# A change to a kernel

A Trainium2 kernel in Tile for eight cores. Each change is traced through the code before it is run; then its result is given, and at the end why.

## The inputs

From the reference program:

~~~python
D_MODEL = 1024
BATCH = 1
SEQ = 256
DEPTH = 1
MEM_LEN = 256
NSA_HEAD_DIM = 64
NSA_WIDTH = D_MODEL // 2
NSA_HEADS = NSA_WIDTH // NSA_HEAD_DIM
NSA_KV_GROUPS = 2
NSA_Q_PER_KV = NSA_HEADS // NSA_KV_GROUPS
CMP_BLOCK = 32
CMP_STRIDE = 16
CMP_HIDDEN = 2 * NSA_HEAD_DIM
SLC_BLOCK = 64
SLC_TOPN = 16
SLC_QBLOCK = 64
WIN = 512
WIN_QBLOCK = 128
FORCE_SCORE = 1e4
HG_DK = 128
HG_DV = HG_DK
HG_HEADS = (D_MODEL - NSA_WIDTH) // HG_DK
HG_CHUNK = 64
XA_HEADS = 4
XA_HEAD_DIM = D_MODEL // XA_HEADS
PEER_HEADS = 8
PEER_NKEYS = 128
PEER_N_EXPERTS = PEER_NKEYS * PEER_NKEYS
PEER_DKEY = 128
PEER_TOPK = 16
PEER_TOKEN_BLOCK = 128
IN_SPLITS = (NSA_WIDTH,) + (NSA_KV_GROUPS * NSA_HEAD_DIM,) * 6 + (NSA_HEADS * 3,) + (HG_HEADS * HG_DK, HG_HEADS * HG_DK, HG_HEADS * HG_DV, HG_HEADS * HG_DV)
IN_COLS = sum(IN_SPLITS)
LN_EPS = 1e-5
NEG_INF = -1e30
DEEPNORM_ALPHA = (2.0 * DEPTH) ** 0.25
DEEPNORM_BETA = (8.0 * DEPTH) ** -0.25
_drawn_inputs = setup_float32
def setup_float32(seed: int = 0) -> dict:
    key = jax.random.key(0)
    ks = jax.random.split(key, 18)
    def nrm(k, shape, scale):
        return jax.random.normal(k, shape, jnp.float32) * scale
    D = D_MODEL
    return {
        'x': nrm(ks[0], (BATCH, SEQ, D), 1.0),
        'mem': nrm(ks[1], (BATCH, MEM_LEN, D), 1.0),
        'w_in': nrm(ks[2], (DEPTH, D, IN_COLS), D ** -0.5),
        'cmp_pos': nrm(ks[3], (DEPTH, 2, CMP_BLOCK, NSA_HEAD_DIM), 0.1),
        'cmp_w1': nrm(ks[4], (DEPTH, 2, CMP_BLOCK * NSA_HEAD_DIM, CMP_HIDDEN), (CMP_BLOCK * NSA_HEAD_DIM) ** -0.5),
        'cmp_w2': nrm(ks[5], (DEPTH, 2, CMP_HIDDEN, NSA_HEAD_DIM), CMP_HIDDEN ** -0.5),
        'hgrn_lb_logits': nrm(ks[6], (DEPTH + 1, HG_HEADS, HG_DK), 0.5),
        'hgrn_norm_w': 1.0 + nrm(ks[7], (DEPTH, HG_HEADS, HG_DV), 0.02),
        'w_out': nrm(ks[8], (DEPTH, D, D), D ** -0.5 * DEEPNORM_BETA),
        'xa_wq': nrm(ks[9], (DEPTH, D, D), D ** -0.5),
        'xa_wkv': nrm(ks[10], (DEPTH, D, 2 * D), D ** -0.5),
        'xa_wo': nrm(ks[11], (DEPTH, D, D), D ** -0.5 * DEEPNORM_BETA),
        'peer_wq': nrm(ks[12], (DEPTH, D, PEER_HEADS * PEER_DKEY), D ** -0.5),
        'peer_subkeys': nrm(ks[13], (DEPTH, PEER_HEADS, 2, PEER_NKEYS, PEER_DKEY // 2), (PEER_DKEY // 2) ** -0.5),
        'peer_down': nrm(ks[14], (DEPTH, PEER_N_EXPERTS, D), D ** -0.5),
        'peer_up': nrm(ks[15], (DEPTH, PEER_N_EXPERTS, D), DEEPNORM_BETA),
        'ln_g': 1.0 + nrm(ks[16], (DEPTH, 3, D), 0.02),
        'ln_b': nrm(ks[17], (DEPTH, 3, D), 0.02),
    }
def setup_float32(seed=0):
    import zlib
    import numpy as np
    out = dict(_drawn_inputs(seed))
    spreads = {}
    factors = {'hgrn_norm_w': 3.239}
    for name, (base, spread) in spreads.items():
        noise = np.random.default_rng([zlib.crc32(name.encode()), seed]).standard_normal(out[name].shape)
        drawn = base * np.exp(spread * noise) if base else spread * noise
        out[name] = jnp.asarray(drawn.astype(out[name].dtype))
    for name, factor in factors.items():
        out[name] = (out[name] * factor).astype(out[name].dtype)
    return out
def setup_inputs():
    return {k: jnp.asarray(v).astype(jnp.bfloat16) for k, v in setup_float32(0).items()}
~~~

## The kernel

This version passes the check below. Parts that the changes do not touch are left out, as marked.

~~~python
import numpy as np
import concourse.bass as bass
import concourse.tile as tile
from concourse import mybir
from concourse.kernels.custom_comms.mesh import (
    tile_mesh_allgather_device,
    tile_mesh_alltoall_device,
)
AX = ("core_a", "core_b", "hbm")
F32 = mybir.dt.float32
BF = mybir.dt.bfloat16
U32 = mybir.dt.uint32
ACT = mybir.ActivationFunctionType
OP = mybir.AluOpType
XX = mybir.AxisListType.X
GROUPS = [list(range(8))]
ALPHA = 2.0 ** 0.25
EPS = 1e-5
NEG = -1e30
DBG = []
def input_shard_spec():
    return {
        "cmp_pos": (None, "core_b", None, None),
        "cmp_w1": (None, "core_b", None, "hbm"),
        "cmp_w2": (None, "core_b", "hbm", None),
        "peer_down": (None, AX, None),
        "peer_up": (None, AX, None),
    }
def _bf16(a):
    import ml_dtypes
    return np.ascontiguousarray(a).astype(ml_dtypes.bfloat16)
def _consts():
    i = np.arange(128)
# ... lines 34 to 44 left out
    for L in range(1, 8):
        B = 1 << L
        lv[:, L, :] = (s // B == t // B) & (s % B < B // 2) & (t % B >= B // 2)
    st = np.zeros((16, 16))
    st[:] = np.array([16 * a if a < 1 else 16 + 8 * (a - 1) if a < 4 else 40 + 4 * (a - 4) for a in range(16)])[:, None]
    ak = np.broadcast_to(np.arange(16)[:, None], (16, 16))
    tb = np.broadcast_to(np.concatenate([st.reshape(-1), ak.reshape(-1)])[None], (128, 512))
    cf = np.zeros((8, 128, 24), np.float32)
    for c in range(8):
        g, kv, half = c // 4, (c // 2) % 2, c % 2
        cf[c, :, 0] = half
        cf[c, :, 1] = 1.0 - half
        cf[c, :, 2] = (1.0 / 16.0) if c < 4 else 0.0
        cf[c, :, 3] = 0.0 if c < 4 else 1.0
        cf[c, :, 4] = (i >= 31).astype(np.float32)
        cf[c, :, 5] = 1.0
# ... lines 61 to 63 left out
    lt = np.concatenate([lv.reshape(128, 1024), tb], axis=1)
    return _bf16(cb), _bf16(lt), cf
def kernel(tc, ins, outs):
    nc = tc.nc
    V, A, T, G = nc.vector, nc.scalar, nc.tensor, nc.gpsimd
    def dbg(name, ap, dt=None):
        if name in DBG:
            shp = list(ap.shape)
            d = nc.dram_tensor("dbg_" + name, shp, ap.dtype)
            nc.sync.dma_start(out=d[tuple(slice(None) for _ in shp)], in_=ap)
    cb_np, lt_np, cf_np = _consts()
    cb_d = nc.inline_tensor(cb_np, name="cst_cb")
# ... lines 76 to 81 left out
    cst = es.enter_context(tc.tile_pool(name="cst", bufs=1))
    wl = es.enter_context(tc.tile_pool(name="wl", bufs=1))
    sm = es.enter_context(tc.tile_pool(name="sm", bufs=1))
    psA = es.enter_context(tc.tile_pool(name="psA", bufs=4, space=bass.MemoryType.PSUM))
    psB = es.enter_context(tc.tile_pool(name="psB", bufs=2, space=bass.MemoryType.PSUM))
    psC = es.enter_context(tc.tile_pool(name="psC", bufs=2, space=bass.MemoryType.PSUM))
    dep = lambda a, b: tc.add_manual_dep(
        a.ins, b.ins.name, mybir.DependencyInfo(mybir.DependencyClass.Sync, mybir.DependencyReason.DATA), reason="order"
    )
    def bank(name, shape, dt=F32):
        return psA.tile(shape, dt, name=name, tag="g")
    def bankB(name, shape, dt=F32):
        return psB.tile(shape, dt, name=name, tag="b")
    def bankC(name, shape, dt=F32):
        return psC.tile(shape, dt, name=name, tag="c")
    A.preload_act_table_set("natural_log_exp_and_others")
    cb = cst.tile([128, 286], BF, name="cb")
    cf = cst.tile([128, 24], F32, name="cf")
    ones = cst.tile([128, 128], BF, name="ones")
    iota_it = cst.tile([128, 128, 8], BF, name="iota_it")
    lt = cst.tile([128, 1536], BF, name="lt")
# ... lines 103 to 105 left out
    eps = cst.tile([128, 1], F32, name="eps")
# ... lines 107 to 109 left out
    big = es.enter_context(tc.tile_pool(name="big", bufs=1))
    stg = es.enter_context(tc.tile_pool(name="stg", bufs=7))
    NDOWN, E1_, E2_, E3_ = 6, 4, 10, 12
    dT = big.tile([128, 16, 8, 128], BF, name="dT", tag="dT")
    xs_pool = tc.tile_pool(name="early", bufs=1)
# ... lines 115 to 119 left out
    xs = ep.tile([128, 2, 1024], BF, name="xs", tag="xs")
    lbl = ep.tile([128, 2], BF, name="lbl")
    nc.sync.dma_start(out=cb[:], in_=cb_d[:, :])
    for tt in range(2):
        nc.sync.dma_start(out=xs[:, tt, :], in_=x[tt * 128 : (tt + 1) * 128, :])
    pid = nc.sync.partition_id()
    g4 = pid // 4
    hh = pid // 2
    wA = ep.tile([128, 8, 128], BF, name="wA")
    wC2 = ep.tile([128, 8, 2, 64], BF, name="wC2")
    wq2 = ep.tile([128, 8, 2, 64], BF, name="wq2")
    wV = ep.tile([128, 8, 131], BF, name="wV")
    w1 = ep.tile([128, 16, 64], BF, name="w1")
    w2 = ep.tile([64, 64], BF, name="w2")
    pos = ep.tile([16, 128], BF, name="pos")
    wF = ep.tile([128, 8, 128], BF, name="wF")
    wIG = ep.tile([128, 8, 256], BF, name="wIG")
    wQ = ep.tile([128, 8, 128], BF, name="wQ")
    nrm = ep.tile([128, 128], BF, name="nrm")
    mem = ep.tile([128, 2, 1024], BF, name="mem", tag="xs")
    wkv = ep.tile([128, 8, 512], BF, name="wkv")
    lnr = cst.tile([48, 128], BF, name="lnr")
    sk = cst.tile([128, 16, 64], BF, name="sk")
    w_out = wl.tile([128, 8, 1024], BF, name="w_out", tag="w_out")
    wq = wl.tile([128, 8, 256], BF, name="wq")
    wo = wl.tile([128, 2, 1024], BF, name="wo")
    pwq = wl.tile([128, 8, 1024], BF, name="pwq", tag="pwq")
    def ld(dst, col, n, src=None, eng=None):
        return (eng or nc.sync).dma_start(out=dst, in_=(w_in if src is None else src)[:, :, bass.ds(col, n)])
    ld(wF[:], hh * 128 + 1816, 128)
    nc.sync.dma_start(
        out=lbl[:], in_=ins["hgrn_lb_logits"][:, bass.ds(hh, 1), :].rearrange("l h d -> d (l h)")
    )
# ... lines 153 to 158 left out
    ld(wC2[:, :, 0, :], (hh - g4 * 2) * 128 + g4 * 64 + 512, 64)
    nc.sync.dma_start(out=pos[:], in_=ins["cmp_pos"][0, 0].rearrange("(i two) d -> i (two d)", two=2))
    nc.sync.dma_start(out=cf[:], in_=cf_d[bass.ds(pid, 1), :, :].rearrange("o p f -> (o p) f"))
    nc.sync.dma_start(out=w1[:], in_=ins["cmp_w1"][0, 0].rearrange("(r p) c -> p r c", p=128))
    ld(wQ[:], hh * 128 + 1304, 128)
    nc.sync.dma_start(out=w2[:], in_=ins["cmp_w2"][0, 0])
    ld(wq2[:, :, 0, :], pid * 64, 64)
    ld(wA[:, :, 0:64], g4 * 64 + 768, 64)
    ld(wA[:, :, 64:128], g4 * 64 + 1024, 64)
    ld(wV[:, :, 128:131], pid * 3 + 1280, 3)
    nc.sync.dma_start(out=lt[:, 0:1024], in_=lt_d[:, 0:1024])
    ld(wIG[:, :, 0:128], hh * 128 + 2328, 128)
    nc.sync.dma_start(
        out=nrm[:], in_=ins["hgrn_norm_w"][0, bass.ds(hh, 1), :].to_broadcast([128, 128])
    )
    nc.sync.dma_start(out=lnr[0:24, :], in_=ins["ln_g"][0].rearrange("l (k p) -> (l k) p", p=128))
    nc.sync.dma_start(out=lnr[24:48, :], in_=ins["ln_b"][0].rearrange("l (k p) -> (l k) p", p=128))
    gates = {}
    gates["cs"] = ld(wIG[:, :, 128:256], hh * 128 + 2840, 128)
    ld(wV[:, :, 0:64], g4 * 64 + 896, 64)
    ld(wV[:, :, 64:128], g4 * 64 + 1152, 64)
    wosrc = ins["w_out"][0].rearrange("(k p) c -> p k c", p=128)
    for i in (2, 3, 0, 1):
        nc.sync.dma_start(out=w_out[:, 2 * i : 2 * i + 2, :], in_=wosrc[:, 2 * i : 2 * i + 2, :])
    wkvs = ins["xa_wkv"][0].rearrange("(k p) c -> p k c", p=128)
    gates["hg"] = nc.sync.dma_start(out=mem[:], in_=ins["mem"][0].rearrange("(k p) d -> p k d", p=128))
    gates["e1"] = ld(wkv[:, :, 256:512], hh * 256 + 1024, 256, wkvs)
    ld(wkv[:, :, 0:256], hh * 256, 256, wkvs)
    ld(wq[:], hh * 256, 256, ins["xa_wq"][0].rearrange("(k p) c -> p k c", p=128))
    gates["x1"] = nc.sync.dma_start(
        out=wo[:], in_=ins["xa_wo"][0].rearrange("(k p) c -> p k c", p=128)[:, bass.ds(hh * 2, 2), :]
    )
    nc.sync.dma_start(out=sk[:], in_=ins["peer_subkeys"][0].rearrange("h c n d -> n (h c) d"))
    pws = ins["peer_wq"][0].rearrange("(k p) c -> p k c", p=128)
    pwl = [
        nc.sync.dma_start(out=pwq[:, 2 * i : 2 * i + 2, :], in_=pws[:, 2 * i : 2 * i + 2, :]) for i in range(4)
    ]
    dsrc = ins["peer_down"][0].rearrange("(e p) d -> p e d", p=128)
    usrc = ins["peer_up"][0].rearrange("(e p) d -> p e d", p=128)
    wz = cst.tile([128, 512], BF, name="wz")
    V.memset(wz[:], 0.0)
    V.memset(ones[:], 1.0)
    V.memset(eps[:], EPS)
    zero = ep.tile([128, 128], F32, name="zero")
    cs = ep.tile([64, 8, 32], F32, name="cs")
    cr = ep.tile([64, 8, 32], F32, name="cr")
    sndH = ep.tile([128, 8, 32], BF, name="sndH")
    sndN = ep.tile([128, 8, 32], BF, name="sndN")
    rcvH = cst.tile([128, 8, 32], BF, name="rcvH")
    rcvN = cst.tile([128, 8, 32], BF, name="rcvN")
    snd2 = ep.tile([128, 8, 8, 32], BF, name="snd2")
    rcv2 = ep.tile([128, 8, 8, 32], BF, name="rcv2")
    G.memset(cs[:], 0.0)
    G.memset(sndH[:], 0.0)
    def warm(n, cols=512):
        for _ in range(n):
            pw = bankC("warm", [128, 512])
            T.matmul(pw[:, 0:cols], lhsT=wz[:, 0:128], rhs=wz[:, 0:cols], start=True, stop=True)
    warm(4)
    xT = ep.tile([128, 8, 256], BF, name="xT", tag="xT")
    for tt in range(2):
        for kh in range(2):
            pt = bank("pt_x", [128, 4, 128], BF)
            for k in range(4):
                k_ = kh * 4 + k
                T.transpose(pt[:, k, :], xs[:, tt, k_ * 128 : (k_ + 1) * 128], ident)
            (A.copy if kh == 0 else V.tensor_copy)(xT[:, kh * 4 : kh * 4 + 4, tt * 128 : (tt + 1) * 128], pt[:])
    own = bass.ds(tth * 128, 128)
    G.tensor_copy(wC2[:, :, 1, :], wC2[:, :, 0, :])
    lb = ep.tile([128, 6], F32, name="lb")
# ... lines 229 to 233 left out
    fe = ep.tile([128, 2, 128], F32, name="fe")
    l1 = ep.tile([128, 2, 128], F32, name="l1")
    l2 = ep.tile([128, 2, 128], F32, name="l2")
    lk = ep.tile([128, 2, 128], F32, name="lk")
    kk = ep.tile([128, 128], F32, name="kk")
    bb = ep.tile([128, 2, 128], F32, name="bb")
    one1 = ep.tile([128, 1], F32, name="one1")
    V.memset(one1[:], 1.0)
    def decay(u):
        A.activation(l1[:, u], fe[:, u], ACT.Ln, scale=lb[:, 1:2], bias=one1[:])
        A.activation(l2[:, u], fe[:, u], ACT.Ln, bias=one1[:])
    def mm8(out, lhsT, rhs):
        for k in range(8):
            T.matmul(out, lhsT=lhsT(k), rhs=rhs(k), start=k == 0, stop=k == 7)
    pso1 = bank("ps_f1", [128, 128])
    mm8(pso1[:], lambda k: wF[:, k, :], lambda k: xT[:, k, own])
    A.activation(fe[:, 1], pso1[:], ACT.Exp, scale=-1.0)
    V.tensor_scalar_min(fe[:, 1], fe[:, 1], 1.0e30)
    decay(1)
    pso0 = bankB("ps_f0", [128, 128])
    mm8(pso0[:], lambda k: wF[:, k, :], lambda k: xT[:, k, 0:128])
    pt = bank("pt_pos", [128, 16], BF)
    T.transpose(pt[:], pos[:], ident[0:16, 0:16])
    posT = ep.tile([128, 2, 8], BF, name="posT")
    psc_ = bank("ps_c", [128, 16, 8, 2])
    mm8(psc_[:].rearrange("p m i r -> p (m i r)"), lambda k: wC2[:, k].rearrange("p a c -> p (a c)"), lambda k: xT[:, k, :])
    A.copy(posT[:], pt[:].rearrange("p (a i) -> p a i", a=2))
    A.activation(lb[:, 3:4], lb[:, 2:3], ACT.Ln)
    V.tensor_tensor_scan(bb[:, 1], l1[:, 1], l2[:, 1], 0.0, OP.add, OP.subtract)
# ... lines 263 to 265 left out
    cbuf = ep.tile([128, 2, 16, 8], BF, name="cbuf")
    for r in range(2):
# ... lines 268 to 271 left out
        )
    psq = bank("ps_hq", [128, 128])
    mm8(psq[:], lambda k: wQ[:, k, :], lambda k: xT[:, k, own])
    qh = ep.tile([128, 128], F32, name="qh")
    A.copy(qh[:], psq[:])
    bo = bb[:, 1]
    D = ep.tile([128, 4, 128], F32, name="D")
    D2 = ep.tile([128, 3, 128], F32, name="D2")
    Ee = ep.tile([128, 7, 128], F32, name="Ee")
    sel = ep.tile([128, 7, 128], F32, name="sel")
    qk = ep.tile([128, 7, 128], BF, name="qk")
    qk0 = ep.tile([128, 3, 128], BF, name="qk0")
    eb = ep.tile([128, 128], F32, name="eb")
    def sel_part(levels, which):
        for L in levels:
            B = 1 << L
            sv = sel[:, L - 1, :].rearrange("p (n b) -> p n b", b=B)
            src = (qh if which else kk)[:].rearrange("p (n b) -> p n b", b=B)
            hf = slice(B // 2, B) if which else slice(0, B // 2)
            G.tensor_copy(sv[:, :, hf], src[:, :, hf])
    def levels_D(E, dst, lo, hi):
        for L in range(lo, hi):
            B = 1 << L
            nb = 128 // B
            bv = bo.rearrange("p (n b) -> p n b", b=B)
            Dv = dst[:, L - lo, :].rearrange("p (n b) -> p n b", b=B)
            mid = bv[:, :, B // 2 - 1 : B // 2].to_broadcast([128, nb, B // 2])
            E.tensor_tensor(Dv[:, :, 0 : B // 2], mid, bv[:, :, 0 : B // 2], OP.subtract)
            E.tensor_tensor(Dv[:, :, B // 2 : B], bv[:, :, B // 2 : B], mid, OP.subtract)
# ... lines 301 to 306 left out
    sel_part((1, 2, 3), 1)
    psh = bank("ps_h", [64, 15])
    for j in range(16):
        a, i = j // 8, j % 8
        T.matmul(psh[:], lhsT=w1[:, j, :], rhs=cbuf[:, a, a : a + 15, i], start=j == 0, stop=j == 15)
    hsq = ep.tile([64, 15], F32, name="hsq")
    hx = ep.tile([64, 15], F32, name="hx")
    hg = ep.tile([64, 15], BF, name="hg")
# ... lines 315 to 326 left out
    qT = ep.tile([128, 256], BF, name="qT")
    kT = ep.tile([128, 256], BF, name="kT")
    psq_ = bank("ps_q", [128, 256])
    mm8(psq_[:], lambda k: wq2[:, k].rearrange("p a c -> p (a c)"), lambda k: xT[:, k, :])
    A.mul(qT[:], psq_[:], 0.125)
    pso = bank("ps_co", [64, 15])
    T.matmul(pso[:], lhsT=w2[:], rhs=hg[:], start=True, stop=True)
    V.tensor_tensor(qk[:, 3:7, :], Ee[:, 3:7, :], sel[:, 3:7, :], OP.mult)
# ... lines 335 to 346 left out
    kpb = ep.tile([128, 128], BF, name="kpb")
# ... lines 348 to 353 left out
    def pat_mm(levels):
        pat = bankC("pat", [128, 4, 128])
        for j, L in enumerate(levels):
            if L:
                T.matmul(pat[:, j, :], lhsT=qk[:, L - 1, :], rhs=qk[:, L - 1, :], start=True, stop=True)
            else:
                T.matmul(pat[:, j, :], lhsT=qk0[:, 1, :], rhs=qk0[:, 0, :], start=True, stop=True)
        return pat
    atT = ep.tile([128, 8, 128], BF, name="atT")
    atT2 = ep.tile([128, 4, 128], BF, name="atT2")
# ... lines 364 to 367 left out
    pt = bankB("pt_kp", [128, 128], BF)
    T.transpose(pt[:], kpb[:], ident)
    kpT = ep.tile([128, 128], BF, name="kpT")
    A.copy(kpT[:], pt[:])
    nm = ep.tile([128, 2, 3], F32, name="nm")
    ssum = ep.tile([128, 2, 2], F32, name="ssum")
    coef = ep.tile([128, 2, 2], F32, name="coef")
    ssc = ep.tile([128, 2], F32, name="ssc")
    coc = ep.tile([128, 2], F32, name="coc")
    pN = {
        (qt, ty): ep.tile([128, 128 * (qt + 1)], BF, name=f"pN{qt}{ty}") for qt in range(2) for ty in range(2)
    }
    pC = ep.tile([128, 2, 15], BF, name="pC")
    sps = {}
    def scores(qt, ty):
        nk = 128 * (qt + 1)
        pr = slice(64 * ty, 64 * ty + 64)
        s = sps[qt, ty] = bank("ps_s", [128, 256])
        T.matmul(s[:, 0:nk], lhsT=qT[pr, qt * 128 : (qt + 1) * 128], rhs=kT[pr, 0:nk], start=True, stop=False)
        T.matmul(s[:, nk - 128 : nk], lhsT=ident, rhs=causal, start=False, stop=True)
    def smax(qt, ty):
        nk = 128 * (qt + 1)
        s = sps[qt, ty]
        V.tensor_reduce(nm[:, qt, 1 + ty : 2 + ty], s[:, 0:nk], axis=XX, op=OP.max, negate=True)
        A.activation(
            pN[qt, ty][:], s[:, 0:nk], ACT.Exp, bias=nm[:, qt, 1 + ty : 2 + ty], accum_out=ssum[:, qt, ty : ty + 1],
        )
# ... lines 395 to 403 left out
    iN = ep.tile([128, 2, 128], BF, name="iN")
# ... lines 405 to 410 left out
    gex = ep.tile([128, 2, 3], F32, name="gex")
    A.activation(gex[:], psgt[:], ACT.Exp, scale=-1.0)
    A.copy(iN[:], psi[:])
    ck = ep.tile([64, 32], F32, name="ck")
    V.tensor_reduce(ck[:], cr[:].rearrange("p r f -> p f r"), axis=XX, op=OP.add)
    ckb = ep.tile([64, 32], BF, name="ckb")
# ... lines 417 to 429 left out
    psg = bankC("ps_g", [128, 128])
    mm8(psg[:], lambda k: xT[:, k, own], lambda k: wIG[:, k, 128:256])
    V.tensor_reduce(nm[:, :, 0], sc[:], axis=XX, op=OP.max, negate=True)
    for qt in range(2):
        A.activation(pC[:, qt, :], sc[:, qt, :], ACT.Exp, bias=nm[:, qt, 0:1], accum_out=ssc[:, qt : qt + 1])
    sg = ep.tile([128, 128], F32, name="sg")
    sgg = ep.tile([128, 128], F32, name="sgg")
    A.activation(sg[:], psg[:], ACT.Exp, scale=-1.0)
    order = []
    blk = 0
    pTp = bank("pt_p", [128, 6, 128], BF)
    for qt, ty in ((1, 0), (1, 1), (0, 0), (0, 1)):
        V.tensor_scalar_mul(pN[qt, ty][:], pN[qt, ty][:], coef[:, qt, ty : ty + 1])
        for kt in range(qt + 1):
            T.transpose(pTp[:, blk, :], pN[qt, ty][:, kt * 128 : (kt + 1) * 128], ident)
            order.append((qt, ty, kt, blk))
            blk += 1
    V.tensor_tensor(atT2[:], pat2[:], lv[:, 0:4, :], OP.mult)
    S0 = ep.tile([128, 128], BF, name="S0")
# ... lines 449 to 453 left out
    pTs = ep.tile([128, 6, 128], BF, name="pTs")
    A.copy(pTs[:], pTp[:])
    pso_ = bankB("ps_ho", [128, 128])
    for j, L in enumerate((4, 5, 6, 7)):
        T.matmul(pso_[:], lhsT=atT[:, L, :], rhs=iN[:, 1, :], start=j == 0, stop=False)
# ... lines 459 to 461 left out
    vN = ep.tile([128, 2, 2, 2, 64], BF, name="vN")
    psv = bank("ps_v", [128, 2, 128])
    for tt in range(2):
        mm8(psv[:, tt], lambda k: xT[:, k, tt * 128 : (tt + 1) * 128], lambda k: wV[:, k, 0:128])
    hs_ = ep.tile([128, 2], F32, name="hs_")
    hjunk = ep.tile([128, 128], F32, name="hjunk")
# ... lines 468 to 472 left out
    V.tensor_tensor(sgg[:], psg[:], nrm[:], OP.mult)
    pTc = bankC("pt_c", [15, 2, 128], BF)
    for qt in range(2):
        V.tensor_scalar_mul(pC[:, qt, :], pC[:, qt, :], coc[:, qt : qt + 1])
        T.transpose(pTc[:, qt, :], pC[:, qt, :], ident)
    V.tensor_tensor(sgg[:], sgg[:], sg[:], OP.mult)
    oh = ep.tile([128, 128], BF, name="oh")
    V.scalar_tensor_tensor(oh[:], pso_[:], hs_[:, 1:2], sgg[:], OP.mult, OP.mult)
    pt = bank("pt_oh", [128, 128], BF)
    T.transpose(pt[:], oh[:], ident)
    dep(gates["hg"], A.copy(sndH[:, bass.ds(ath * 4, 4), :], pt[:].rearrange("p (s t) -> p s t", s=4)))
    tile_mesh_alltoall_device(tc, rcvH[:], sndH[:], replica_groups=GROUPS, stream="hg")
    vc = ep.tile([15, 2, 64], BF, name="vc")
    pCs = ep.tile([15, 2, 128], BF, name="pCs")
# ... lines 487 to 491 left out
    V.tensor_copy(pCs[:], pTc[:])
    oN = bank("ps_oN", [128, 256])
    for qt in range(2):
        q = slice(qt * 128, qt * 128 + 128)
# ... lines 496 to 503 left out
    tile_mesh_alltoall_device(tc, rcvN[:], sndN[:], replica_groups=GROUPS, stream="nsa")
    pt = bankB("pt_ln", [128, 48], BF)
    T.transpose(pt[:], lnr[:], ident[0:48, 0:48])
    lng = cst.tile([128, 6, 8, 32], F32, name="lng")
    lngs = cst.tile([128, 48], F32, name="lngs")
    V.tensor_copy(lngs[:], pt[:])
    G.tensor_copy(lng[:].rearrange("p l k t -> p (l k) t"), lngs[:].unsqueeze(2).to_broadcast([128, 48, 32]))
    xres = cst.tile([128, 8, 32], BF, name="xres")
# ... lines 512 to 514 left out
    memT = ep.tile([128, 8, 256], BF, name="memT", tag="xT")
    def mem_T(tt):
        pt = bankB("pt_m", [128, 8, 128], BF)
        for k in range(8):
            T.transpose(pt[:, k, :], mem[:, tt, k * 128 : (k + 1) * 128], ident)
        return A.copy(memT[:, :, tt * 128 : (tt + 1) * 128], pt[:])
    kvk = cst.tile([128, 2, 256], BF, name="kvk")
    kvv = cst.tile([128, 2, 256], BF, name="kvv")
    def mem_k(d2):
        ps = bankC("ps_mk", [128, 256])
        for k in range(8):
            T.matmul(ps[:], lhsT=wkv[:, k, d2 * 128 : (d2 + 1) * 128], rhs=memT[:, k, :], start=k == 0, stop=k == 7)
        return lambda: A.mul(kvk[:, d2, :], ps[:], 1.0 / 16)
    def mem_v(mt):
        ps = bankC("ps_mv", [128, 256])
        for k in range(8):
            T.matmul(ps[:], lhsT=memT[:, k, mt * 128 : (mt + 1) * 128], rhs=wkv[:, k, 256:512], start=k == 0, stop=k == 7)
        V.tensor_copy(kvv[:, mt, :], ps[:])
    hN = cst.tile([128, 4, 32], BF, name="hN")
    pwo = bank("ps_wo", [128, 8, 32])
    T.matmul(pwo[:].rearrange("p k t -> p (k t)"), lhsT=wz[:, 0:128], rhs=wz[:, 0:256], start=True, stop=False)
    for k in range(4):
        for ct in range(8):
            T.matmul(
                pwo[:, ct, :], lhsT=w_out[:, 4 + k, ct * 128 : ct * 128 + 128],
                rhs=rcvH[:, bass.ds(tt4 + 2 * k, 1), :].rearrange("p o t -> p (o t)"), start=False, stop=False,
            )
    warm(3)
    dep(gates["e1"], V.tensor_tensor(hN[:], rcvN[:, 0::2], rcvN[:, 1::2], OP.add))
    for k in range(4):
        for ct in range(8):
            T.matmul(
                pwo[:, ct, :], lhsT=w_out[:, k, ct * 128 : ct * 128 + 128], rhs=hN[:, k, :], start=False, stop=k == 3 and ct == 7
            )
    skT = cst.tile([128, 8, 128], BF, name="skT")
    def sk_T():
        pt = bankB("pt_sk", [128, 8, 128], BF)
        for h in range(8):
            T.transpose(pt[:, h, :], sk[:, 2 * h : 2 * h + 2, :].rearrange("p a d -> p (a d)"), ident)
        A.copy(skT[:], pt[:])
    dl = []
    dw = []
    def down_ld(e):
        if e < 8:
            if not dw:
                dw.append(wl.tile([128, 8, 1024], BF, name="dw", tag="w_out"))
            dst = dw[0][:, e, :]
        else:
            dst = stg.tile([128, 1024], BF, name="dst", tag="dst")[:]
        dl.append((nc.sync.dma_start(out=dst, in_=dsrc[:, e, :]), dst))
    dps = {}
    def down_T(e):
        pt = dps[e] = (bank if e == 5 else bankC if e in (1, 3) else bankB)("pt_d", [128, 8, 128], BF)
        for k in range(8):
            T.transpose(pt[:, k, :], dl[e][1][:, k * 128 : (k + 1) * 128], ident)
    def down_E(e, eng=None):
        (eng or A.copy)(dT[:, e], dps.pop(e)[:])
    def layer_norm(acc, res, li, outs_, n=32, steps=False, bg=lambda: None):
        sh = [128, 8, n]
        nm_ = "_%d" % n
        y = sm.tile(sh, F32, name="ln_y", tag="ln_y" + nm_)
        yb = sm.tile([128, 8, 2, n], BF, name="ln_yb", tag="ln_yb" + nm_)
        gm = sm.tile(sh, F32, name="ln_gm", tag="ln_gm" + nm_)
        m2 = sm.tile([128, n], F32, name="ln_m2", tag="ln_m2" + nm_)
        var = sm.tile([128, n], F32, name="ln_v", tag="ln_v" + nm_)
# ... lines 580 to 584 left out
        yield
        st = bank("ps_ln", [128, 2, n])
        for k in range(8):
            T.matmul(
                st[:].rearrange("p a t -> p (a t)"), lhsT=ones[:], rhs=yb[:, k].rearrange("p a t -> p (a t)"),
                start=k == 0, stop=k == 7,
            )
        bg()
        A.activation(m2[:], st[:, 0], ACT.Square, scale=1.0 / 1024)
        V.scalar_tensor_tensor(var[:], st[:, 1], 1.0 / 1024, m2[:], OP.mult, OP.subtract)
# ... lines 595 to 602 left out
        yield [eng.tensor_tensor(o, y[:], bw, OP.add) for eng, o in outs_]
    def ln_now(*a, **k):
        return list(layer_norm(*a, **k))[-1]
    x1f = cst.tile([128, 8, 32], F32, name="x1f")
    x1 = cst.tile([128, 8, 32], BF, name="x1")
    x1a = ep.tile([128, 8, 8, 32], BF, name="x1a")
    ln_now(pwo[:], xres[:], 0, ((V, x1[:]), (V, x1f[:])))
    dbg("x1", x1[:])
    tile_mesh_allgather_device(
# ... lines 612 to 614 left out
    mem_T(0)
    dep(gates["x1"], mem_T(1))
    mem_v(0)
    mem_v(1)
    mem_k(0)()
    mem_k(1)()
    qx = cst.tile([128, 2, 128], BF, name="qx")
    psx = bank("ps_xq", [128, 2, 128])
    for d2 in range(2):
        for k in range(8):
            T.matmul(
                psx[:, d2].rearrange("p (r t) -> p r t", r=4), lhsT=wq[:, k, d2 * 128 : (d2 + 1) * 128],
                rhs=x1a[:, bass.ds(tth * 4, 4), k, :], start=k == 0, stop=k == 7,
            )
    V.tensor_copy(qx[:], psx[:])
    warm(1)
    s_ = bank("ps_xs", [128, 256])
    for d2 in range(2):
        T.matmul(s_[:], lhsT=qx[:, d2, :], rhs=kvk[:, d2, :], start=d2 == 0, stop=d2 == 1)
    xst = cst.tile([128, 4], F32, name="xst")
    V.tensor_reduce(xst[:, 0:1], s_[:], axis=XX, op=OP.max, negate=True)
    px = cst.tile([128, 256], BF, name="px")
# ... lines 637 to 639 left out
    sk_T()
    warm(2)
    pt = bank("pt_px", [128, 2, 128], BF)
    for mt in range(2):
        T.transpose(pt[:, mt, :], px[:, mt * 128 : (mt + 1) * 128], ident)
    pxT = cst.tile([128, 2, 128], BF, name="pxT")
    V.tensor_copy(pxT[:], pt[:])
    warm(1)
    pxo = bank("ps_xo", [128, 2, 128])
    for d2 in range(2):
        for mt in range(2):
# ... lines 651 to 653 left out
            )
    warm(1)
    ox = cst.tile([128, 2, 128], BF, name="ox")
    V.tensor_copy(ox[:], pxo[:])
    for half in range(2):
        ps = bankC("ps_xwo", [128, 4, 128])
        for c4 in range(4):
            ct = half * 4 + c4
            for d2 in range(2):
                T.matmul(
                    ps[:, c4, :], lhsT=wo[:, d2, ct * 128 : (ct + 1) * 128], rhs=ox[:, d2, :],
                    start=d2 == 0, stop=d2 == 1,
                )
        if half == 0:
            V.tensor_copy(snd2[:, bass.ds(vth * 4, 4), 0:4, :], ps[:].rearrange("p c (j t) -> p j c t", j=4))
        else:
            s2 = A.copy(snd2[:, bass.ds(ath * 4, 4), 4:8, :], ps[:].rearrange("p c (j t) -> p j c t", j=4))
    tile_mesh_alltoall_device(
        tc, rcv2[:].rearrange("p r c t -> p r (c t)"), snd2[:].rearrange("p r c t -> p r (c t)"), replica_groups=GROUPS
    )
    for e in range(8):
        down_ld(e)
    dep(pwl[3], s2)
    nc.sync.dma_start(out=lt[:, 1024:1536], in_=lt_d[:, 1024:1536])
    warm(7)
    ps = bank("ps_xa", [128, 8, 32])
    for r in range(4):
        T.matmul(
            ps[:].rearrange("p k t -> p (k t)"), lhsT=ident,
            rhs=rcv2[:, bass.ds(tt4 + 2 * r, 1)].rearrange("p o k t -> p (o k t)"), start=r == 0, stop=r == 3,
        )
    x2f = cst.tile([128, 8, 32], F32, name="x2f")
    x2h = cst.tile([128, 2, 8, 32], BF, name="x2h")
    x2w = ln_now(ps[:], x1f[:], 1, ((V, x2h[:, 0]), (V, x2f[:])), bg=lambda: [down_T(e) for e in range(4)])[0]
    for e in range(8, 16):
        down_ld(e)
    dep(dl[8][0], x2w)
    V.tensor_tensor(x2h[:, 1], x2f[:], x2h[:, 0], OP.subtract)
    down_E(0)
    down_E(1)
    A.preload_act_table_set("gelu_and_others")
    down_E(2, V.tensor_copy)
    down_E(3, V.tensor_copy)
    x2a = cst.tile([128, 8, 256], BF, name="x2a")
    tile_mesh_allgather_device(
        tc, x2a[:], x2h[:, 0].rearrange("p k t -> p (k t)"), "R p f -> S p R f", replica_groups=GROUPS
    )
    ps = bank("ps_pq", [128, 8, 2, 32])
    for ct in range(8):
        for k in range(8):
            T.matmul(
                ps[:, ct], lhsT=pwq[:, k, ct * 128 : (ct + 1) * 128], rhs=x2h[:, :, k, :], start=k == 0, stop=k == 7,
            )
    down_T(4)
    down_E(4)
    down_T(5)
    down_E(5)
    qpf = cst.tile([128, 8, 32], F32, name="qpf")
    qp = cst.tile([128, 2, 8, 32], BF, name="qp")
    V.tensor_copy(qpf[:], ps[:, :, 1, :])
    V.tensor_tensor(qpf[:], qpf[:], ps[:, :, 0, :], OP.add)
    V.tensor_copy(qp[:, 0], qpf[:])
    V.tensor_tensor(qp[:, 1], qpf[:], qp[:, 0], OP.subtract)
    gat = wl.tile([128, 16, 512], BF, name="ga", tag="w_out")[:].rearrange("p a (b c) -> p (a b) c", b=2)
    ga = {0: gat[:, 0:12, :], 12: gat[:, 12:16, :]}
    x2r = x2a[:].rearrange("p r (k t) -> p r k t", k=8)
    def expert_a(e):
        ps = bank("ps_a", [128, 8, 32])
        for k in range(8):
            T.matmul(ps[:], lhsT=dT[:, e, k, :], rhs=x2r[:, :, k, :], start=k == 0, stop=k == 7)
        A.activation(ga[e // 12 * 12][:, e % 12, :], ps[:].rearrange("p r t -> p (r t)"), ACT.Gelu)
    expert_a(0)
    psc = [bankC("psc", [128, 256]) for _ in range(2)]
    for h in range(8):
        u, h4 = h // 4, h % 4
        for c in range(2):
            pr = slice(64 * c, 64 * c + 64)
# ... lines 731 to 736 left out
    lp = es.enter_context(tc.tile_pool(name="late", bufs=1))
    up = lp.tile([128, 16, 1024], BF, name="up")
    ul = []
    for i in range(8):
        q, hf = slice(256 * (i // 2), 256 * (i // 2) + 256), slice(8 * (i % 2), 8 * (i % 2) + 8)
        ul.append(nc.sync.dma_start(out=up[:, hf, q], in_=usrc[:, hf, q]))
        dep(ul[i], ul[i - 2] if i >= 2 else dl[14 + i][0])
    def steps(lo, hi):
        for e in range(lo, hi):
            if e + 5 < 16:
                down_T(e + 5)
                down_E(e + 5)
            expert_a(e)
    steps(1, E1_)
    vals = lp.tile([128, 2, 2, 16], F32, name="vals")
    idx = lp.tile([128, 2, 2, 16], U32, name="idx")
    idf = lp.tile([128, 2, 2, 16], F32, name="idf")
    dif = lp.tile([128, 2, 16], F32, name="dif")
    idx2 = lp.tile([128, 2, 2, 16, 16], BF, name="idx2")
    uc = [(u, c) for u in range(2) for c in range(2)]
    srep = {k: lp.tile([128, 128], F32, name="srep%d%d" % k) for k in uc}
# ... lines 758 to 772 left out
    NC = 88
    cand = lp.tile([128, 2, NC], F32, name="cand")
    crep = lp.tile([128, 2, NC], F32, name="crep")
    top = lp.tile([128, 2, 16], F32, name="top")
    pos2 = lp.tile([128, 2, 16], U32, name="pos2")
    posf = lp.tile([128, 2, 16], BF, name="posf")
    bpos = lp.tile([128, 2, 16], U32, name="bpos")
    bf_ = lp.tile([128, 2, 16], BF, name="bf_")
    mk = lp.tile([128, 2, 2, 16], F32, name="mk")
    mku = lp.tile([128, 2, 16], U32, name="mku")
    wg = lp.tile([128, 2, 16], F32, name="wg")
    wd = lp.tile([128, 2, 16], F32, name="wd")
    wst = lp.tile([128, 2, 4], F32, name="wst")
    rt = lp.tile([128, 3, 2, 16], BF, name="rt")
    rtT = lp.tile([128, 3, 32], BF, name="rtT")
# ... lines 788 to 809 left out
    eq = lp.tile([128, 2, 2, 16, 16], BF, name="eq")
# ... lines 811 to 837 left out
    NG = 4
    gr = [lp.tile([128, 8, 16, 8], BF, name=f"gr{j}") for j in range(NG)]
    ohs = {}
    def onehots(j):
        ts = slice(j * 8, j * 8 + 8)
        oh1 = lp.tile([128, 128, 8], BF, name="oh1", tag="oh1", bufs=2)
        oh2 = lp.tile([128, 128, 8], BF, name="oh2", tag="oh2", bufs=2)
        def bc(i):
            return rtT[:, i, ts].unsqueeze(1).to_broadcast([128, 128, 8])
        V.tensor_tensor(oh1[:], iota_it[:], bc(0), OP.is_equal)
        V.tensor_tensor(oh2[:], iota_it[:], bc(1), OP.is_equal)
        V.tensor_tensor(oh1[:], oh1[:], bc(2), OP.mult)
        ohs[j] = (oh1, oh2)
    def gate_out(j):
        oh1, oh2 = ohs[j]
        gs = lp.tile([128, 128, 8], BF, name="gs", tag="gs", bufs=2)
        for q4 in range(2):
            pg = bankC("pg", [128, 4, 128])
            for i in range(4):
                T.matmul(pg[:, i, :], lhsT=oh2[:, :, q4 * 4 + i], rhs=oh1[:, :, q4 * 4 + i], start=True, stop=True)
            A.copy(gs[:, :, q4 * 4 : q4 * 4 + 4], pg[:].rearrange("p j i -> p i j"))
        tile_mesh_alltoall_device(
            tc, gr[j][:].rearrange("p r e t -> p r (e t)"), gs[:].rearrange("p (c e) t -> p c (e t)", c=8),
            replica_groups=GROUPS, stream="gates",
        )
    Hs = {}
    def make_H(j, parts=((0, 12), (12, 16))):
        for lo, hi in parts:
            H = lp.tile([128, hi - lo, 8, 8], BF, name="H", tag="H%d" % lo, bufs=2)
            gv = ga[lo].rearrange("p e (r t) -> p e r t", r=8)[:, :, :, j * 8 : j * 8 + 8]
            V.tensor_tensor(H[:], gv, gr[j][:].rearrange("p r e t -> p e r t")[:, lo:hi], OP.mult)
            Hs.setdefault(j, []).append(H)
    rcv4 = [lp.tile([128, 8, 8, 8], BF, name=f"rcv4{j}") for j in range(NG)]
    def finish(j0, ng, pool, tag):
        n = 8 * ng
        pf = bank("ps_fs", [128, 8, ng, 8])
        for jj in range(ng):
            for r in range(8):
                T.matmul(pf[:, :, jj, :], lhsT=ident, rhs=rcv4[j0 + jj][:, r], start=r == 0, stop=r == 7)
        x3 = lp.tile([128, 8, n], BF, name=f"x3{j0}")
        ln = layer_norm(
            pf[:].rearrange("p k j t -> p k (j t)"), x2f[:, :, j0 * 8 : j0 * 8 + n], 2, ((V, x3[:]),), n=n
        )
        next(ln)
        yield
        next(ln)
        yield
        fr = pool.tile([n, 8, 1024], BF, name=f"fr{j0}", tag=tag)[:]
        fo = lp.tile([n, 1024], BF, name=f"fo{j0}")
        for h in range(2):
            pt = bank("pt_f", [n, 4, 128], BF)
            for k in range(4):
                T.transpose(pt[:, k, :], x3[:, h * 4 + k, :], ident)
            (V.tensor_copy if h else A.copy)(fo[:, h * 512 : h * 512 + 512], pt[:].rearrange("p k d -> p (k d)"))
        tile_mesh_allgather_device(
            tc, fr, fo[:], "R p f -> S p R f", replica_groups=GROUPS, stream="final"
        )
        nc.sync.dma_start(out=outs[0][0].rearrange("(r t) d -> t r d", r=8)[j0 * 8 : j0 * 8 + n], in_=fr)
        yield
    fin = [finish(0, 2, wl, "pwq"), finish(2, 1, wl, "w_out"), finish(3, 1, big, "dT")]
    def expert_u(j, hooks):
        H = Hs[j]
        ps = bankB("ps_u", [128, 8, 8, 8])
        for dt_ in range(8):
            for e in range(16):
                T.matmul(
                    ps[:, dt_].rearrange("p s t -> p (s t)"), lhsT=up[:, e, dt_ * 128 : (dt_ + 1) * 128],
                    rhs=H[e // 12][:, e % 12].rearrange("p r t -> p (r t)"), start=e == 0, stop=e == 15,
                )
            if dt_ in hooks:
                hooks[dt_]()
        snd4 = lp.tile([128, 8, 8, 8], BF, name="snd4", tag="snd4", bufs=2)
        V.tensor_copy(snd4[:, 0:4], ps[:, :, 0:4, :].rearrange("p d s t -> p s d t"))
        A.copy(snd4[:, 4:8], ps[:, :, 4:8, :].rearrange("p d s t -> p s d t"))
        tile_mesh_alltoall_device(
            tc, rcv4[j][:].rearrange("p r k t -> p r (k t)"), snd4[:].rearrange("p r k t -> p r (k t)"),
            replica_groups=GROUPS, stream="parts",
        )
    onehots(0)
    steps(E1_, 10)
    gate_out(0)
    onehots(1)
    steps(10, 12)
    gate_out(1)
    onehots(2)
    steps(12, 14)
    gate_out(2)
    onehots(3)
    make_H(0, ((0, 12),))
    steps(14, 16)
    make_H(0, ((12, 16),))
    A.preload_act_table_set("natural_log_exp_and_others")
    expert_u(0, {1: lambda: gate_out(3), 4: lambda: make_H(1)})
    expert_u(1, {2: lambda: make_H(2)})
    expert_u(2, {2: lambda: make_H(3), 5: lambda: next(fin[0])})
    next(fin[0])
    expert_u(3, {3: lambda: next(fin[0]), 6: lambda: next(fin[1])})
    for j in (1, 1, 2, 2, 2):
        next(fin[j])
    ms.__exit__(None, None, None)
    es.close()
~~~

## The check

Each version is built for the chip and then run in the instruction-level simulator with its race detector on. The run must end, and the outputs must be finite and agree with the reference within bounds. A version can fail by a data race, a semaphore race, a deadlock, NaN or inf, wrong values, a read of memory that it has not written, or a refusal by the build. The simulator fills memory that was never written with NaN and refuses most reads of bytes that still belong to an earlier tile. Tile gives a tile its slot at its first write; tiles of one tag take their slots in the order in which the code first writes them, while other ready work may be reordered; a deadlock over slots is found when the kernel is built. The race detector takes semaphore waits and drains, with what follows from them, as order. Queue order serves between TensorE's matmuls and transposes, except in the row-tile case below; on another engine it does not order a compute instruction's write after an earlier compute instruction's read, whatever the distance. It also counts as data races, when nothing orders them, two engines on one PSUM bank and 32-partition quadrant, reads included; two matmuls from different row tiles of one tiling mode into one bank and quadrant; and two Pool instructions in which different Q7 cores both read or both write the same 16 partitions, the cores being counted from each operand's start partition. A wait on an engine's compute instruction covers its earlier compute instructions. Most reads of SBUF or PSUM bytes last written under another tensor's name are refused, padding included.

## Change 1, to the kernel above

~~~diff
--- before.py
+++ after.py
@@ -141,8 +141,8 @@
     lnr = cst.tile([48, 128], BF, name="lnr")
     sk = cst.tile([128, 16, 64], BF, name="sk")
     w_out = wl.tile([128, 8, 1024], BF, name="w_out", tag="w_out")
-    wq = wl.tile([128, 8, 256], BF, name="wq")
-    wo = wl.tile([128, 2, 1024], BF, name="wo")
+    wq = wl.tile([128, 8, 256], BF, name="wq", tag="wq")
+    wo = wl.tile([128, 2, 1024], BF, name="wo", tag="wo")
     pwq = wl.tile([128, 8, 1024], BF, name="pwq", tag="pwq")
     def ld(dst, col, n, src=None, eng=None):
         return (eng or nc.sync).dma_start(out=dst, in_=(w_in if src is None else src)[:, :, bass.ds(col, n)])
@@ -190,9 +190,10 @@
     )
     nc.sync.dma_start(out=sk[:], in_=ins["peer_subkeys"][0].rearrange("h c n d -> n (h c) d"))
     pws = ins["peer_wq"][0].rearrange("(k p) c -> p k c", p=128)
-    pwl = [
-        nc.sync.dma_start(out=pwq[:, 2 * i : 2 * i + 2, :], in_=pws[:, 2 * i : 2 * i + 2, :]) for i in range(4)
-    ]
+    def pw_ld(i):
+        return nc.sync.dma_start(out=pwq[:, 2 * i : 2 * i + 2, :], in_=pws[:, 2 * i : 2 * i + 2, :])
+    for i in range(3):
+        pw_ld(i)
     dsrc = ins["peer_down"][0].rearrange("(e p) d -> p e d", p=128)
     usrc = ins["peer_up"][0].rearrange("(e p) d -> p e d", p=128)
     wz = cst.tile([128, 512], BF, name="wz")
@@ -564,7 +565,7 @@
         dl.append((nc.sync.dma_start(out=dst, in_=dsrc[:, e, :]), dst))
     dps = {}
     def down_T(e):
-        pt = dps[e] = (bank if e == 5 else bankC if e in (1, 3) else bankB)("pt_d", [128, 8, 128], BF)
+        pt = dps[e] = (bank if e == 3 else bankC if e == 1 else bankB)("pt_d", [128, 8, 128], BF)
         for k in range(8):
             T.transpose(pt[:, k, :], dl[e][1][:, k * 128 : (k + 1) * 128], ident)
     def down_E(e, eng=None):
@@ -671,9 +672,12 @@
     tile_mesh_alltoall_device(
         tc, rcv2[:].rearrange("p r c t -> p r (c t)"), snd2[:].rearrange("p r c t -> p r (c t)"), replica_groups=GROUPS
     )
-    for e in range(8):
+    down_ld(0)
+    down_ld(1)
+    pw_ld(3)
+    for e in range(2, 8):
         down_ld(e)
-    dep(pwl[3], s2)
+    dep(dl[0][0], s2)
     nc.sync.dma_start(out=lt[:, 1024:1536], in_=lt_d[:, 1024:1536])
     warm(7)
     ps = bank("ps_xa", [128, 8, 32])
@@ -684,7 +688,7 @@
         )
     x2f = cst.tile([128, 8, 32], F32, name="x2f")
     x2h = cst.tile([128, 2, 8, 32], BF, name="x2h")
-    x2w = ln_now(ps[:], x1f[:], 1, ((V, x2h[:, 0]), (V, x2f[:])), bg=lambda: [down_T(e) for e in range(4)])[0]
+    x2w = ln_now(ps[:], x1f[:], 1, ((V, x2h[:, 0]), (V, x2f[:])), bg=lambda: (down_T(0), down_T(1), warm(4)))[0]
     for e in range(8, 16):
         down_ld(e)
     dep(dl[8][0], x2w)
@@ -692,8 +696,6 @@
     down_E(0)
     down_E(1)
     A.preload_act_table_set("gelu_and_others")
-    down_E(2, V.tensor_copy)
-    down_E(3, V.tensor_copy)
     x2a = cst.tile([128, 8, 256], BF, name="x2a")
     tile_mesh_allgather_device(
         tc, x2a[:], x2h[:, 0].rearrange("p k t -> p (k t)"), "R p f -> S p R f", replica_groups=GROUPS
@@ -704,24 +706,23 @@
             T.matmul(
                 ps[:, ct], lhsT=pwq[:, k, ct * 128 : (ct + 1) * 128], rhs=x2h[:, :, k, :], start=k == 0, stop=k == 7,
             )
-    down_T(4)
-    down_E(4)
-    down_T(5)
-    down_E(5)
+    down_T(2)
+    down_E(2)
+    down_T(3)
+    down_E(3)
     qpf = cst.tile([128, 8, 32], F32, name="qpf")
     qp = cst.tile([128, 2, 8, 32], BF, name="qp")
     V.tensor_copy(qpf[:], ps[:, :, 1, :])
     V.tensor_tensor(qpf[:], qpf[:], ps[:, :, 0, :], OP.add)
     V.tensor_copy(qp[:, 0], qpf[:])
     V.tensor_tensor(qp[:, 1], qpf[:], qp[:, 0], OP.subtract)
-    gat = wl.tile([128, 16, 512], BF, name="ga", tag="w_out")[:].rearrange("p a (b c) -> p (a b) c", b=2)
-    ga = {0: gat[:, 0:12, :], 12: gat[:, 12:16, :]}
+    ga = [wl.tile([128, 8, 256], BF, name="ga%d" % i, tag=("wq", "wo")[i]) for i in range(2)]
     x2r = x2a[:].rearrange("p r (k t) -> p r k t", k=8)
     def expert_a(e):
         ps = bank("ps_a", [128, 8, 32])
         for k in range(8):
             T.matmul(ps[:], lhsT=dT[:, e, k, :], rhs=x2r[:, :, k, :], start=k == 0, stop=k == 7)
-        A.activation(ga[e // 12 * 12][:, e % 12, :], ps[:].rearrange("p r t -> p (r t)"), ACT.Gelu)
+        A.activation(ga[e // 8][:, e % 8, :], ps[:].rearrange("p r t -> p (r t)"), ACT.Gelu)
     expert_a(0)
     psc = [bankC("psc", [128, 256]) for _ in range(2)]
     for h in range(8):
@@ -743,9 +744,9 @@
         dep(ul[i], ul[i - 2] if i >= 2 else dl[14 + i][0])
     def steps(lo, hi):
         for e in range(lo, hi):
-            if e + 5 < 16:
-                down_T(e + 5)
-                down_E(e + 5)
+            if e + 3 < 16:
+                down_T(e + 3)
+                down_E(e + 3)
             expert_a(e)
     steps(1, E1_)
     vals = lp.tile([128, 2, 2, 16], F32, name="vals")
@@ -861,12 +862,12 @@
             replica_groups=GROUPS, stream="gates",
         )
     Hs = {}
-    def make_H(j, parts=((0, 12), (12, 16))):
+    def make_H(j, parts=((0, 8), (8, 16))):
         for lo, hi in parts:
-            H = lp.tile([128, hi - lo, 8, 8], BF, name="H", tag="H%d" % lo, bufs=2)
-            gv = ga[lo].rearrange("p e (r t) -> p e r t", r=8)[:, :, :, j * 8 : j * 8 + 8]
+            H = lp.tile([128, hi - lo, 8, 8], BF, name="H", tag="H%d_%d" % (lo, hi), bufs=1 if hi - lo == 4 else 2)
+            gv = ga[lo // 8][:, lo % 8 : (hi - 1) % 8 + 1].rearrange("p e (r t) -> p e r t", r=8)[:, :, :, j * 8 : j * 8 + 8]
             V.tensor_tensor(H[:], gv, gr[j][:].rearrange("p r e t -> p e r t")[:, lo:hi], OP.mult)
-            Hs.setdefault(j, []).append(H)
+            Hs.setdefault(j, {}).update({e: H[:, e - lo] for e in range(lo, hi)})
     rcv4 = [lp.tile([128, 8, 8, 8], BF, name=f"rcv4{j}") for j in range(NG)]
     def finish(j0, ng, pool, tag):
         n = 8 * ng
@@ -897,18 +898,21 @@
     fin = [finish(0, 2, wl, "pwq"), finish(2, 1, wl, "w_out"), finish(3, 1, big, "dT")]
     def expert_u(j, hooks):
         H = Hs[j]
-        ps = bankB("ps_u", [128, 8, 8, 8])
-        for dt_ in range(8):
-            for e in range(16):
-                T.matmul(
-                    ps[:, dt_].rearrange("p s t -> p (s t)"), lhsT=up[:, e, dt_ * 128 : (dt_ + 1) * 128],
-                    rhs=H[e // 12][:, e % 12].rearrange("p r t -> p (r t)"), start=e == 0, stop=e == 15,
-                )
-            if dt_ in hooks:
-                hooks[dt_]()
         snd4 = lp.tile([128, 8, 8, 8], BF, name="snd4", tag="snd4", bufs=2)
-        V.tensor_copy(snd4[:, 0:4], ps[:, :, 0:4, :].rearrange("p d s t -> p s d t"))
-        A.copy(snd4[:, 4:8], ps[:, :, 4:8, :].rearrange("p d s t -> p s d t"))
+        for half in range(2):
+            ps = bankB("ps_u", [128, 4, 8, 8])
+            for d4 in range(4):
+                dt_ = half * 4 + d4
+                for e in range(16):
+                    T.matmul(
+                        ps[:, d4].rearrange("p s t -> p (s t)"), lhsT=up[:, e, dt_ * 128 : (dt_ + 1) * 128],
+                        rhs=H[e].rearrange("p r t -> p (r t)"), start=e == 0, stop=e == 15,
+                    )
+                if dt_ in hooks:
+                    hooks[dt_]()
+            (A.copy if half else V.tensor_copy)(
+                snd4[:, :, half * 4 : half * 4 + 4, :], ps[:].rearrange("p d s t -> p s d t")
+            )
         tile_mesh_alltoall_device(
             tc, rcv4[j][:].rearrange("p r k t -> p r (k t)"), snd4[:].rearrange("p r k t -> p r (k t)"),
             replica_groups=GROUPS, stream="parts",
@@ -923,16 +927,15 @@
     steps(12, 14)
     gate_out(2)
     onehots(3)
-    make_H(0, ((0, 12),))
+    make_H(0, ((0, 8), (8, 12)))
     steps(14, 16)
     make_H(0, ((12, 16),))
     A.preload_act_table_set("natural_log_exp_and_others")
     expert_u(0, {1: lambda: gate_out(3), 4: lambda: make_H(1)})
     expert_u(1, {2: lambda: make_H(2)})
-    expert_u(2, {2: lambda: make_H(3), 5: lambda: next(fin[0])})
-    next(fin[0])
-    expert_u(3, {3: lambda: next(fin[0]), 6: lambda: next(fin[1])})
-    for j in (1, 1, 2, 2, 2):
+    expert_u(2, {1: lambda: make_H(3), 3: lambda: next(fin[0]), 5: lambda: next(fin[0])})
+    expert_u(3, {1: lambda: next(fin[0]), 3: lambda: next(fin[1]), 5: lambda: next(fin[1])})
+    for j in (1, 2, 2, 2):
         next(fin[j])
     ms.__exit__(None, None, None)
     es.close()
~~~

### Trace

1. The hunks in order.
   - `wq`, `wo`: gain the tags "wq" and "wo" in pool `wl`, 4096 B per partition each.
   - `pwl` becomes `pw_ld(i)`; parts 0..2 are loaded early.
   - `down_T`: bank choice for e=3 and e=5 changes (tags g, b, c).
   - Loads: `down_ld(0)`, `down_ld(1)`, `pw_ld(3)`, then e=2..7; the edge moves to `dep(dl[0][0], s2)`.
   - The `bg` of the second norm: two transposes groups plus `warm(4)`, instead of four groups.
   - The copies for e=2,3 move after `ps_pq`; those of 4,5 move into `steps`.
   - `ga`: two tiles in tags "wq" and "wo", instead of one in "w_out".
   - `steps`: lead of 3 instead of 5.
   - `make_H`: new parts, tags, bufs, and a dictionary by expert.
   - `expert_u`: two half-bank tiles and new copies into `snd4`.
   - The tail: new hook keys and `fin` calls.

2. Do the new `ga` tiles fit and meet free slots? `wl.tile([128, 8, 256], BF...)` is 4096 B; `wq` is 8·256·2 = 4096 B and `wo` 2·1024·2 = 4096 B. The last readers are the `psx` matmuls for `wq` and the `ps_xwo` matmuls for `wo`, both ahead of `expert_a(0)` in the code. `ga0` is first written by e=0 and `ga1` by e=8, so each waits on the release of its old tenant. Index: e=0 gives ga[0][0], e=7 ga[0][7], e=8 ga[1][0], e=15 ga[1][7]. Closed.

3. Tag "w_out" now has w_out, dw, fr2. `dw` is last read by `down_T(7)`, at e=4 of `steps`. `fr2` is the destination of the second `finish`, much later. The order of first writes is still the code order.

4. Is `pwq` complete before it is read? `pw_ld(3)` writes `pwq[:, 6:8, :]`; `ps_pq` reads `pwq[:, k, ...]` for k=0..7 later in the code. The range is disjoint from parts 0..2, under the same tile name, and Tile orders the read after the write. No printed line still uses `pwl`.

5. Can `dep(dl[0][0], s2)` close a cycle? `dep(ul[i], ul[i - 2])` shows that the first argument waits for the second. So the first expert load waits for a ScalarE copy coded before it, which rests on `ps_xwo`. `dl[0]` waits also for the release of `w_out`, after the `pwo` matmuls. Neither depends on a later load. `dl` is still appended in order 0..15, so `dl[e]` and `dl[14+i]` name the right loads.

6. The `bg` call: tag b gets pt_d(0); tag c gets pt_d(1), then four `warm` tiles. Suspicion: can the warms starve with two slots in c while pt_d(1) is held until `down_E(1)`, coded after the norm? The first warm takes the other slot and frees it after its matmul. If a warm took pt_d(1)'s slot instead, it would wait for `down_E(1)`, which needs only the transposes already ahead on TensorE. ScalarE work before that copy needs `st`, whose matmuls precede `bg()`. The middle of `layer_norm` is partly left out, but the printed `bg()` sits after the statistics matmuls. There is no cycle.

7. Expert order. Copies made: 0,1 before the gather; 2,3 after `ps_pq`; then `steps(1, 4)` makes 4,5,6; e=5 makes 8; e=12 makes 15; e=13..15 fail `e + 3 < 16`. `expert_a(e)` reads dT[:, e]: e=1,2,3 were made earlier; e=4 was made at e=1; e=15 at e=12. All 16 blocks are written before their reads. pt_d(3) takes a slot of tag g beside ps_pq; four slots exist, and ps_xa and ps_ln are released by the norm. Both copies now run on ScalarE after the gelu preload; the Trainium skill's page "ScalarE: Activation LUTs" lists copy as filler in every set.

8. The staging slots. `stg` has 7: e=8..14 fill them, and `dl[15]` waits for `down_T(8)`, which moves from e=3 to e=5. `ul[1]` waits for `dl[15]`, and ul[3],5,7 follow. Does anything before e=5 need `up`? Its only printed reader is `expert_u`, after `steps(14, 16)`. TensorE needs dl[15] only at e=12. No cycle; only later arrival of `up`.

9. `make_H` by hand.
   - (0,8): ga[0][:, 0:8]. (8,12): ga[1][:, 0 : 11%8+1] = 0:4. (12,16): ga[1][:, 4 : 15%8+1] = 4:8. (8,16): ga[1][:, 0:8].
   - 256 splits as r=8, t=32, and j·8 picks 8; `gr` viewed as p e r t gives [128, hi-lo, 8, 8]. Shapes agree.
   - For j=0, part (8,12) runs after `steps(12, 14)`, by which e=8..11 are written; part (12,16) runs after e=15.
   - The dictionary covers 0..15 for every j, with `H[:, e - lo]`.
   - Slots: H0_8 holds j=0,1; j=2 waits for the release after `expert_u(0)`, and its hook sits in `expert_u(1)`. H8_16 holds j=1,2; j=3 waits for `expert_u(1)`, hooked in `expert_u(2)` at dt 1. H8_12 and H12_16 have one tenant each. No wait points forward.

10. Space. H was 2·1536 + 2·512 = 4096 B; it is now 2·1024 + 2·1024 + 512 + 512 = 5120 B, growth 1024 B per partition. The other moves reuse slots. The printed tiles in the late phase:
   - `lp` about 81184 B, `wl` 40960, `big` 32768, `stg` 14336.
   - `cst` about 33228 and `sm` about 6000.
   - The sum is near 208476 B, against about 208 KiB.

   Tiles in left-out lines cannot be counted, so the total cannot be formed. Tightness is real, but no printed line shows an overflow.

11. `expert_u`: `ps` [128,4,8,8] fp32 is 1024 B, in one bank. For half 0, dt_=0..3; for half 1, dt_=4..7. Does `start` of a later d4 destroy an earlier group? The Trainium skill's page on PSUM says that `first_mm` clears bits, not data; each 16-matmul group is finished before the next starts, so finished columns stay. Output `snd4[:, :, 4h:4h+4, :]` is [128,8,4,8]; input "p d s t -> p s d t" is [128,8,4,8]. Index (s, d, t) matches the old layout, and both halves are written before the exchange. PSUM source and bf16 SBUF destination are legal for VectorE and ScalarE.

12. Slots of tag b: half 0 and half 1 take the two; the next expert's half 0 waits for the VectorE copy of the previous half 0. Hooks use tag c (`gate_out`) and tag g (`finish`), so no hook takes a b slot. The VectorE copy of half 0 is coded after hook 3; in `expert_u(2)` that hook reads rcv4[0] and rcv4[1], whose exchanges are both already issued. No wait on the current expert arises.

13. The `fin` counts: each generator yields three times. fin[0]: dt 3 and dt 5 of `expert_u(2)`, dt 1 of `expert_u(3)`. fin[1]: dt 3, dt 5 of `expert_u(3)`, then once after. fin[2]: three times after. `finish(2, ...)` reads rcv4[2], exchanged at the end of `expert_u(2)`; `finish(3, ...)` follows the last exchange. The n=8 norm tiles, one buffer each, go to fin[2] only after fin[1] ended. The three "final" gathers keep their order. Targets: fr0 in pwq (free after `ps_pq`), fr2 in w_out, fr3 in dT (free after e=15).

14. Weighing. No index, slot or order fault follows from the printed lines. The riskiest new accesses are the `ga1` reads in two parts, closed by `gv = ga[lo // 8][:, lo % 8 : (hi - 1) % 8 + 1]` and the order of `steps`, and the slot chains of `ga` and `H`, closed by releases that all lie earlier than their waiters. The residual risk is the 1 KiB growth against a nearly full SBUF, and the longer wait of `dl[15]`. A pass is expected.

Verdict before the run: it passes the check (chance of passing: 86 in 100).

### Result

The version passed the check.

## Why change 1 passed

A near version deadlocked:

~~~text
concourse.bass_interp.DeadlockException: Deadlock detected!
Tile dst_1011 (needed by I-1012, InstDMACopy from kernel.py::565) is waiting for a slot of tag 'dst' (without tag= or offset=, a tile's tag is its name) of pool 'stg' (bufs=7); all of that tag's slots are held by dst_1001, dst_1003, dst_1005, dst_1007, dst_1009, dst_997, dst_999.
Tile ga_1115 (needed by I-1125, InstActivation from kernel.py::726) is waiting for a slot of tag 'w_out' of pool 'wl' (bufs=1); all of that tag's slots are held by dw_911.
Tile pt_d_1213 (needed by I-1214, InstMatmult from kernel.py::570) is waiting for a slot of tag 'b' of pool 'psB' (bufs=2); all of that tag's slots are held by pt_d_1173, pt_d_1193.
[cut]
~~~

From that version to this one (the hunks that bear on the fault; 3 others are left out):

~~~diff
--- before.py
+++ after.py
@@ -142,6 +142,6 @@
     sk = cst.tile([128, 16, 64], BF, name="sk")
     w_out = wl.tile([128, 8, 1024], BF, name="w_out", tag="w_out")
-    wq = wl.tile([128, 8, 256], BF, name="wq")
-    wo = wl.tile([128, 2, 1024], BF, name="wo")
+    wq = wl.tile([128, 8, 256], BF, name="wq", tag="wq")
+    wo = wl.tile([128, 2, 1024], BF, name="wo", tag="wo")
     pwq = wl.tile([128, 8, 1024], BF, name="pwq", tag="pwq")
     def ld(dst, col, n, src=None, eng=None):
@@ -717,6 +717,5 @@
     V.tensor_copy(qp[:, 0], qpf[:])
     V.tensor_tensor(qp[:, 1], qpf[:], qp[:, 0], OP.subtract)
-    gat = wl.tile([128, 16, 512], BF, name="ga", tag="w_out")[:].rearrange("p a (b c) -> p (a b) c", b=2)
-    ga = {0: gat[:, 0:12, :], 12: gat[:, 12:16, :]}
+    ga = [wl.tile([128, 8, 256], BF, name="ga%d" % i, tag=("wq", "wo")[i]) for i in range(2)]
     x2r = x2a[:].rearrange("p r (k t) -> p r k t", k=8)
     def expert_a(e):
@@ -724,5 +723,5 @@
         for k in range(8):
             T.matmul(ps[:], lhsT=dT[:, e, k, :], rhs=x2r[:, :, k, :], start=k == 0, stop=k == 7)
-        A.activation(ga[e // 12 * 12][:, e % 12, :], ps[:].rearrange("p r t -> p (r t)"), ACT.Gelu)
+        A.activation(ga[e // 8][:, e % 8, :], ps[:].rearrange("p r t -> p (r t)"), ACT.Gelu)
     expert_a(0)
     psc = [bankC("psc", [128, 256]) for _ in range(2)]
~~~

The place most likely to break was the first write of `ga`, by `A.activation(...)` of `expert_a(0)`. In the near version `ga` shared tag "w_out" with `dw`, whose last reader is `down_T(7)`. With `down_T(e + 3)` that is coded at e=4 of `steps`, after that activation.

The message names this: the Gelu's `ga_1115` waits for the slot held by `dw_911`, and `pt_d_1213` waits for tag "b", held by `pt_d_1173` and `pt_d_1193`. These are likely blocks 6, 4 and 5. The `A.copy` calls that would free tag "b" stand behind the Gelu on ScalarE, in the written order that the kernel's `manual_schedule` keeps. So block 7 is never transposed and `dw` never released. `dst_1011`, likely expert 15, waits downstream.

In the kernel before change 1 `ga` also used "w_out". There blocks 4 and 5 were copied before `expert_a(0)`, so `down_T(6)` and `down_T(7)` took the two "b" slots without waiting for a ScalarE copy coded behind the Gelu.

Here `tag=("wq", "wo")[i]` keeps it right: the old tenants are last read by the `psx` and `ps_xwo` matmuls, both earlier in the code. The rule comes from the code and the message. Tile finds the deadlock while building, so no program reaches a chip.

The trace in hindsight. The forecast was right. Step 2 decided it: both new `ga` slots have last readers coded before `expert_a(0)`. Step 3 placed `down_T(7)` at e=4 but did not say that this would have blocked a `ga` left in "w_out"; the shorter lead is what makes the retagging necessary.

One count is off. Step 10's "`cst` about 33228" recounts to 33392 from the printed tiles, so its "near 208476 B" becomes about 208640 B; the 1024 B growth of `H` is right.

Steps 6 and 10 rested partly on left-out lines. The pass settles step 10's doubt over space and step 8's over the later `dl[15]`, for the build and the simulator.

To carry over. When the transpose lead before a slot-sharing tile is shortened, check that the old tenant's last reader can issue without a PSUM slot whose freeing copy stands behind the new tenant's first write on the same engine.
